# A change to a kernel

A Trainium2 kernel in raw Bass. Each change is traced through the code before it is run; then its result is given, and at the end why.

## The inputs

From the reference program:

~~~python
D_MODEL = 1024
BATCH = 1
SEQ = 256
DEPTH = 1
DEC_BATCH = 8
DEC_SEQ = 1
PAST_LEN = 2048
PAGE_SIZE = 128
D_MIX = D_MODEL
CONV_CH = D_MIX // 2
CONV_WIDTH = 31
GDN_HEADS = 4
GDN_DK = 128
GDN_DV = 128
GDN_QK = GDN_HEADS * GDN_DK
GDN_V = GDN_HEADS * GDN_DV
QKV_CH = 2 * GDN_QK + GDN_V
SHORT_CONV = 4
GDN_CHUNK = 64
N_MEM = 256
X_HEADS = 4
X_HEAD_DIM = D_MODEL // X_HEADS
N_EXPERTS = 32
TOP_K = 4
D_EXPERT = D_MODEL
SWIGLU_LIMIT = 7.0
SWIGLU_ALPHA = 1.702
NORM_EPS = 1e-6
OFF_QKV = 2 * CONV_CH
OFF_Z = OFF_QKV + QKV_CH
OFF_A = OFF_Z + GDN_V
OFF_B = OFF_A + GDN_HEADS
P_IN = OFF_B + GDN_HEADS
kernel_name = 'hymba_conformer_gdn_moe_step'
~~~

The reference program's inputs, by name, type and shape:

~~~text
x_prompt: float32 [1, 256, 1024]
mem_prompt: float32 [1, 256, 1024]
x_sample: float32 [8, 1, 1024]
state_conformer_conv: float32 [1, 8, 30, 512]
state_gdn_conv: float32 [1, 8, 3, 1536]
state_gdn: float32 [1, 8, 4, 128, 128]
cache_mem_k: float32 [1, 8, 256, 4, 256]
cache_mem_v: float32 [1, 8, 256, 4, 256]
w_in: float32 [1, 1024, 3080]
b_glu: float32 [1, 1024]
w_dw: float32 [1, 31, 512]
b_dw: float32 [1, 512]
ln_g: float32 [1, 512]
ln_b: float32 [1, 512]
w_sc: float32 [1, 4, 1536]
a_log: float32 [1, 4]
dt_bias: float32 [1, 4]
g_onorm: float32 [1, 128]
w_out: float32 [1, 1024, 1024]
g_mix: float32 [1, 1024]
g_xattn: float32 [1, 1024]
g_mem: float32 [1, 1024]
w_xq: float32 [1, 1024, 1024]
w_mk: float32 [1, 1024, 1024]
w_mv: float32 [1, 1024, 1024]
w_xo: float32 [1, 1024, 1024]
g_moe: float32 [1, 1024]
w_router: float32 [1, 1024, 32]
b_router: float32 [1, 32]
w_gu: float32 [1, 32, 1024, 2048]
b_gu: float32 [1, 32, 2048]
w_dn: float32 [1, 32, 1024, 1024]
b_dn: float32 [1, 32, 1024]
g_final: float32 [1024]
~~~

## The kernel

This version passes the check below. Parts that the changes do not touch are left out, as marked.

~~~python
import math
from contextlib import ExitStack
import concourse.bass as bass
from concourse import mybir
ALU = mybir.AluOpType
ACT = mybir.ActivationFunctionType
AX = mybir.AxisListType
F32 = mybir.dt.float32
I32 = mybir.dt.int32
U32 = mybir.dt.uint32
P = 128
def pre_moe_jobs(levels, sample_groups):
# ... lines 13 to 54 left out
def bass_hymba_step(nc, a, outs):
# ... lines 56 to 58 left out
    (y_prompt, y_sample, o_conf_p, o_short_p, o_gdn_p, o_mem_k, o_mem_v, o_conf_s, o_short_s, o_gdn_s) = outs
    TP = x_prompt.shape[1]
    TS = x_sample.shape[0]
    T = TP + TS
    D = x_prompt.shape[2]
    KT = D // P
    NT = TP // P
    H = st_gdn.shape[2]
    BH = TS * H
    E = w_gu.shape[1]
# ... lines 69 to 78 left out
    SLOTS = 64
    RANKED = SLOTS - x_sample.shape[0]
    EPS = 1e-6
    SCATTER_BANKS = (7, 6, 0, 1)
    ADD_ORDER = [4 * (n % 2) + n // 2 for n in range(8)]
    GROUP = 4
    NG = BH // GROUP
    ROWS = [(0, 0, P), (1, P, P), (2, TP, TS)]
    with ExitStack() as ctx:
        def sb(name, shape, dt=F32):
            t = ctx.enter_context(nc.sbuf_tensor(name, shape, dt))
            return t[tuple(slice(None) for _ in shape)]
        sems = {}
        def sem(name):
            if name not in sems:
                sems[name] = ctx.enter_context(nc.semaphore(name))
            return sems[name]
# ... lines 96 to 102 stand in the diff
            return bank[job(key) % 8]
        def open_bank(pe, key):
            n = job(key)
            if key not in TAIL and n >= 8:
                pe.wait_ge(sem(f"drained{n % 8}"), n // 8)
        def uses(key):
            n = job(key)
            if key in TAIL:
                return sum(1 for m in range(N_PRE) if m % 8 == n % 8) + 1
            return n // 8 + 1
        def filled(ins, key):
            ins.then_inc(sem(f"filled{job(key) % 8}"), 1)
# ... lines 115 to 118 left out
        def wait_drained(eng, *key):
            eng.wait_ge(sem(f"drained{job(key) % 8}"), uses(key))
        ring = sb("ring", [P, 12, 2048])
        region_m = sb("region_m", [P, 8192])
        region_p = sb("region_p", [P, 10560])
        scratch = ring[:, 8:12, :].rearrange("p s n -> p (s n)")
# ... lines 125 to 127 left out
        ident = sb("ident", [P, P])
        tri = sb("tri", [P, P])
        tri_strict = sb("tri_strict", [P, P])
        ones = sb("ones", [P, P])
        iota = sb("iota", [P, 2 * SLOTS])
        par = sb("par", [P, 2, P])
        xT = sb("xT", [P, KT, T])
        hT = sb("hT", [P, KT, T])
        mix = sb("mix", [P, KT, T])
        rn = sb("rn", [P, 2, T])
        folded = sb("folded", [P, T])
        fold = sb("fold", [P, E])
        sig = sb("sig", [P, 2, T])
        wab = sb("wab", [P, KT, E])
        iota_s = wab.rearrange("p k n -> p (k n)")[:, 0:2 * SLOTS]
        own_slot = wab.rearrange("p k n -> p (k n)")[:, 2 * SLOTS:2 * SLOTS + E]
        wr = sb("wr", [P, KT, E])
        br_bc = sb("br_bc", [P, E])
        small = sb("small", [P, 512])
        eps_t = sb("eps_t", [P, 4])
        inv_len = carve(region_m, 0, 2 * H * T, "p (f t) -> p f t", f=2 * H)
        x_tok = carve(region_m, 0, 3 * D, "p (t d) -> p t d", t=3)
        xn_tok = carve(region_m, 3 * D, 3 * D, "p (t d) -> p t d", t=3)
# ... lines 151 to 159 left out
        mix_sq = mix
        def tiles(base, at):
            return [carve(base, at + c * 512, 512, "p (h n) -> p h n", h=H) for c in range(NT)]
# ... lines 163 to 175 left out
        mem_tok = carve(region_p, 3204, 2 * D, "p (t d) -> p t d", t=2)
        mk_tok = carve(region_m, 4096, 2 * D, "p (t d) -> p t d", t=2)
        mv_tok = carve(region_m, 6144, 2 * D, "p (t d) -> p t d", t=2)
        qT = carve(region_p, 0, KT * T, "p (c t) -> p c t", c=KT)
        oT = carve(region_p, 2112, KT * T, "p (c t) -> p c t", c=KT)
        probs = carve(region_p, 4224, 2048, "p (t h m) -> p t h m", t=NT, h=XH)
        pT = carve(region_p, 6272, 2048, "p (h u t) -> p h u t", h=XH, u=2)
        q_bc = carve(region_p, 6272, 4096, "p (s n) -> p s n", s=4)
        kv = [v.rearrange("p (t d) -> p t d", t=2)
              for v in [ring[:, 8 + i, :] for i in range(4)] + [region_m[:, 4096:6144]]]
        NKV = len(kv)
        s_sc = sb("s_sc", [P, 2, BH])
# ... lines 188 to 192 left out
        s_prod = [carve(region_p, 2112 + 512 * m, 512) for m in range(2)]
        v_blocks = carve(region_p, 5252, 8 * P, "p (r n) -> p r n", r=8)
        s_pr = mix[0:BH, 0, 0:NMEM]
        q_s = mix[0:TS, 2:6, :].rearrange("p a b -> p (a b)")[:, 0:D]
        s_attn_rows = mix[:, 2:4, :].rearrange("p a b -> p (a b)")[:, 0:512]
# ... lines 198 to 204 stand in the diff
        lg_rep = carve(region_p, 3200, 3 * (E + 4), "p (t e) -> p t e", t=3)
        top8 = carve(region_p, 3328, 24, "p (t e) -> p t e", t=3)
        key8 = carve(region_p, 3360, 24, "p (t e) -> p t e", t=3)
        mask = carve(region_p, 3392, 3 * E, "p (t e) -> p t e", t=3)
        gate = carve(region_p, 3488, 3 * E, "p (t e) -> p t e", t=3)
        posm = carve(region_p, 3584, 3 * E, "p (t e) -> p t e", t=3)
        neg_top = carve(region_p, 3680, 4)
        gsum = carve(region_p, 3688, 4)
        cmax = carve(region_p, 3696, 8)
        sel = carve(region_p, 4000, 3 * SLOTS, "p (t s) -> p t s", t=3)
        gsel = carve(region_p, 4192, 3 * P, "p (t s) -> p t s", t=3)
        scat = carve(region_p, 4576, T)
        one_hot = carve(region_p, 4840, SLOTS)
        hg_rows = carve(region_p, 4904, 512)
        xg = carve(region_p, 5416, 512)
        xl = carve(region_p, 5928, 512)
        sg = carve(region_p, 6440, 512)
        act_rows = carve(region_p, 6952, 512)
        y_rows = carve(region_p, 7464, 512)
# ... lines 224 to 231 stand in the diff
        for name, n in (("mix", 8), ("xattn", 8), ("mem", 8), ("moe", 8), ("b_glu", 8),
                        ("b_dw", CF), ("ln_g", CF), ("ln_b", CF), ("onorm", 1), ("w_sc", SC * QF)):
            PR[name] = at
            at += n
        PAR_ROWS = at
# ... lines 237 to 282 left out
        def wslot(g):
            return ring[:, 2 * (g % 4):2 * (g % 4) + 2, :].rearrange("p s n -> p (s n)").rearrange(
                "p (k n) -> p k n", k=KT)
        block = ctx.enter_context(nc.Block())
        PIECES = 6
        NSLOT = 8
        UNROLL = 4
# ... lines 290 to 293 left out
        EXTRA = NSLOT
        extra = [v.rearrange("p a b -> p (a b)")[:, 0:2 * D] for v in (hT, mix)]
        def slot_of(n, first):
            return n if first and n <= EXTRA else (n - 1) % NSLOT
        def piece_slot(j):
            if j < 6:
                return ring[:, 2 * j:2 * j + 2, :].rearrange("p s n -> p (s n)")
            return region_m[:, 4096 * (j - 6):4096 * (j - 5)]
        def gu_rows(j, v):
            return extra[v] if j == EXTRA else piece_slot(j)[:, 2 * v * D:2 * (v + 1) * D]
        def landed(q, n):
            return 48 * q + 16 * ((n - 1) // NSLOT + 1)
        def landed_first(n):
            return 32 if n == EXTRA else 16 if n < EXTRA else 16 * ((n - 1) // NSLOT + 1)
        @block.sync
        def _(sp):
# ... lines 310 to 331 left out
            for g, (_, w, c0) in enumerate(GROUPS):
# ... lines 333 to 343 left out
                if g == 7:
# ... lines 345 to 349 left out
                    for c in range(NT):
# ... lines 351 to 359 left out
            for n in (0, 1, 4, 5, 6, 7, 2, 3):
# ... lines 361 to 369 left out
                sp.dma_start(piece_slot(n), piece_src(n // PIECES, n % PIECES)).then_inc(sem(f"piece{n}"), 16)
            for i in range(6):
                wait_filled(sp, "h_tok", i)
            wait_filled(sp, "s_attn_t")
            src = piece_src(EXTRA // PIECES, EXTRA % PIECES)
            for v in range(2):
                sp.dma_start(extra[v], src[:, 2 * v * D:2 * (v + 1) * D]).then_inc(sem(f"piece{EXTRA}"), 16)
            for n in range(EXTRA + 1, PIECES * UNROLL):
# ... lines 378 to 394 stand in the diff
            pool.memset(ident[:, :], 0.0)
            pool.memset(tri[:, :], 1.0)
            pool.memset(tri_strict[:, :], 1.0)
            pool.memset(masks, 0.0)
# ... lines 399 to 403 left out
            pool.iota(iota[:, :], [[0, 2], [1, SLOTS]], 1, 0, allow_small_or_imprecise_dtypes=True).then_inc(
                sem("const0"), 1)
            pool.wait_ge(sem("const0"), 1)
            pool.memset(iota[:, :].rearrange("p (u s) -> p u s", u=2)[:, :, RANKED:SLOTS], -1e6)
            pool.affine_select(out=ident[:, :], in_=ident[:, :], compare_op=ALU.not_equal, fill=1.0, base=0,
# ... lines 409 to 414 left out
            for j in range(4):
                ins = pool.tensor_copy(pick[:, j, :, :].rearrange("p k h -> p (k h)"), ident[:, 33 * j:33 * j + 29:4])
# ... lines 417 to 429 left out
            pool.dma_start(o_conf_s[0, :, 0:HC - 1, :], st_conf[0, :, 1:HC, :]).then_inc(sem("stores"), 16)
            pool.dma_start(o_short_s[0, :, 0:HS - 1, :], st_short[0, :, 1:HS, :]).then_inc(sem("stores"), 16)
            wait_filled(pool, "ab")
            pool.iota(own_slot, [[0, E]], RANKED + 1, 1, allow_small_or_imprecise_dtypes=True)
            pool.iota(iota_s, [[0, 2], [1, SLOTS]], 1, 0, allow_small_or_imprecise_dtypes=True).then_inc(
                sem("sample_slots"), 1)
            pool.wait_ge(sem("sample_slots"), 1)
            pool.memset(iota_s.rearrange("p (u s) -> p u s", u=2)[:, :, 0:RANKED], -1e6).then_inc(
# ... lines 438 to 454 left out
            for t in range(2):
                for hf in range(2):
                    wait_drained(pool, "mk", 2 * hf + t)
# ... lines 458 to 461 left out
            for b in range(TS):
                if b >= 4:
                    pool.wait_ge(sem("k_used"), b - 3)
                pool.dma_start(q_bc[:, b % 4, :], q_scratch[b:b + 1, :].to_broadcast([P, D])).then_inc(
# ... lines 466 to 469 left out
            for d in range(8):
                wait_drained(pool, "attn", d)
            wait_filled(pool, "s_attn", 1)
            pool.dma_start(bias_sb[0:E, :], b_gu[0, :, 0:D]).then_inc(sem("biases_in"), 16)
# ... lines 474 to 485 stand in the diff
                open_bank(pe, key)
                pe.wait_ge(sem(f"group{g % 4}"), 16 * (g // 4 + 1))
                w = wslot(g)
                for k in range(KT):
# ... lines 490 to 494 left out
            def token_sums(key, sq, s, copies):
                open_bank(pe, key)
                pe.wait_ge(sem(s), 1)
                for t in range(NT):
                    pe.matmul(ps(key)[:, 2 * t:2 * t + 2], sq[:, t * P:(t + 1) * P], ones[:, 0:2], start=True, stop=True)
                for j in range(copies):
                    m = pe.matmul(ps(key)[32 * j:32 * j + 32, 2 * NT:2 * NT + 2], sq[:, TP:TP + 32], ones[:, 0:2],
                                  start=True, stop=True)
                filled(m, key)
            def column_sums(key, sq, n, width):
                open_bank(pe, key)
                for i, k in enumerate(range(n)):
# ... lines 507 to 516 left out
            def fold_rows(key, src, n):
# ... lines 518 to 520 left out
                for t, r0, m in ROWS:
                    ins = pe.matmul(ps(key)[0:m, n * t:n * t + n], folded[:, r0:r0 + m], fold[:, 0:n], start=True,
# ... lines 523 to 525 left out
            def stay_busy(dst, n, r=4):
                for _ in range(n):
                    pe.matmul(dst[:, 0:r * P].rearrange("p (r n) -> p r n", r=r), ones[:, :],
                              ones[:, :].unsqueeze(1).to_broadcast([P, r, P]), start=True, stop=True)
            pe.wait_ge(sem("ones_set"), 1)
            for key in sorted(JOB, key=JOB.get):
# ... lines 532 to 535 left out
                if kind == "gmix":
# ... lines 537 to 539 left out
                    filled(pe.transpose(ps(key)[:, 0:8], rows[0:8, 0, :], ident[0:8, 0:8]), key)
                elif kind == "param":
# ... lines 542 to 545 left out
                    filled(pe.transpose(ps(key)[:, 0:n], rows[0:n, key[1], :], ident[0:n, 0:n]), key)
                elif kind in ("xn_t", "x_t"):
# ... lines 548 to 550 left out
                    for t, r0, m in ROWS:
                        if key == ("xn_t", 0):
                            pe.wait_ge(sem(f"xn{t}"), 1)
                        ins = pe.transpose(ps(key)[:, r0:r0 + m], rows_in[0:m, t, c * P:(c + 1) * P], ident[0:m, 0:m])
# ... lines 555 to 852 left out
                elif kind == "s_prob_t":
                    open_bank(pe, key)
                    pe.wait_ge(sem("s_probs"), 1)
                    for m in range(2):
                        ins = pe.transpose(ps(key)[:, m * BH:(m + 1) * BH], s_pr[:, m * P:(m + 1) * P],
                                           ident[0:BH, 0:BH])
# ... lines 859 to 874 left out
                elif kind == "s_attn_t":
                    open_bank(pe, key)
                    wait_drained(pe, "s_attn", 1)
                    for n in range(4):
                        ins = pe.transpose(ps(key)[:, n * P:(n + 1) * P], s_attn_rows[:, n * P:(n + 1) * P],
                                           ident[:, :])
# ... lines 881 to 894 left out
                elif kind == "h_tok":
                    t, hf = divmod(key[1], 2)
                    _, r0, m = ROWS[t]
                    open_bank(pe, key)
                    for u in range(4):
                        ins = pe.transpose(ps(key)[0:m, u * P:(u + 1) * P], hT[:, 4 * hf + u, r0:r0 + m], ident[:, :])
# ... lines 901 to 914 left out
            def halves(n, lhs, rhs0, rhs1, start, stop):
                for u, rhs in ((0, rhs0), (1, rhs1)):
                    ins = pe.matmul(bank[n][u * SLOTS:(u + 1) * SLOTS, :], lhs, rhs, start=start, stop=stop)
                return ins
            def gather(i, last):
                pe.wait_ge(sem("sel_ready"), i + 1)
                pe.wait_ge(sem("hg_rows_ready"), i + 1)
                for t, r0, m in ROWS[0:last + 1]:
                    ins = halves(2, sel[0:m, t, :], h_tok[0:m, t, 0:512], h_tok[0:m, t, 512:1024], t == 0, t == last)
                ins.then_inc(sem("gathered"), 1)
            def turn(n, dst_bank, s):
                for c in range(4):
                    ins = pe.transpose(bank[dst_bank][:, c * P:(c + 1) * P], n[:, c * P:(c + 1) * P], ident[:, :])
                ins.then_inc(sem(s), 1)
            def turn_gathered(i):
# ... lines 930 to 953 stand in the diff
                        pe.wait_ge(sem("scat_added"), 8 * i + (n - 2))
                    pe.matmul(bank[SCATTER_BANKS[n % 4]][:, 0:T], y_rows[u * SLOTS:(u + 1) * SLOTS, c * P:(c + 1) * P],
                              scat[u * SLOTS:(u + 1) * SLOTS, :], start=True, stop=True).then_inc(
                        sem("scattered"), 1)
            gather(0, 2)
            stay_busy(bank[4], 3, 1)
# ... lines 960 to 986 stand in the diff
                    n = PIECES * u + s
                    j = slot_of(n, first)
                    pe.wait_ge(sem(f"piece{j}"), landed_first(n) if first else landed(q, n))
                    w = piece_slot(j)
                    for v in range(4):
                        ins = halves(5, act_t[:, v, (s - 4) * SLOTS:(s - 3) * SLOTS],
                                     w[:, v * D:v * D + 512], w[:, v * D + 512:(v + 1) * D],
                                     False, s == 5 and v == 3)
# ... lines 995 to 1035 stand in the diff
                act.dma_start(dst, src).then_inc(sem(s), 16)
            load(rows[PR["mix"]:PR["mix"] + 8, 0, :], g_mix[0].rearrange("(c p) -> c p", p=P), "gmix_in")
            load(short_rows, st_short[0].rearrange("b j c -> (b j) c"), "short_in")
            load(dtb, dt_bias[0:1, :].to_broadcast([P, H]), "ab_par")
            load(alog, a_log[0:1, :].to_broadcast([P, H]), "ab_par")
# ... lines 1041 to 1053 left out
            def gain_and_square(kind, d, gain, sq, h_sem, sq_sem):
                wait_drained(act, kind, d)
                act.mul(hT[:, d, :], xT[:, d, :], pcol(gain, d)).then_inc(sem(h_sem), 1)
                act.activation(sq[:, d * T:(d + 1) * T], xT[:, d, :], ACT.Square).then_inc(sem(sq_sem), 1)
            def token_roots(key, n, dst, s, bias):
                wait_filled(act, *key)
                link(act.activation(dst[0:n, :], ps(key)[0:n, 0:6:2], ACT.Ln, bias=eps_t[0:n, 0:1], scale=1.0 / D))
                drained(act.activation(dst[0:n, :], dst[0:n, :], ACT.Exp, scale=-0.5, bias=bias), key)
# ... lines 1062 to 1068 left out
            link(act.activation(x_rs, x_ss, ACT.Ln, bias=eps_t[:, 0:1], scale=1.0 / D))
# ... lines 1070 to 1073 left out
            for c in range(1, 8, 2):
                wait_filled(act, "xn_t", c)
                drained(act.mul(hT[:, c, :], ps(("xn_t", c))[:, 0:T], pcol("mix", c)), ("xn_t", c))
# ... lines 1077 to 1091 left out
            def tail_g(j):
                wait_filled(act, "tail_g", j)
                drained(act.copy(tail_g_rows[j], ps(("tail_g", j))[0:HS + TS, :]), ("tail_g", j))
            for f in range(QF):
                wait_filled(act, "qkv", f)
                drained(act.copy(u_raw[:, f, HS:HS + T], ps(("qkv", f))[:, 0:T]), ("qkv", f))
                if f == 1:
                    softplus_parts()
                if 1 <= f <= 8:
                    wait_filled(act, "x_t", f - 1)
                    drained(act.copy(xT[:, f - 1, :], ps(("x_t", f - 1))[:, 0:T]), ("x_t", f - 1))
                if f in (6, 10):
                    tail_g(f // 4 - 1)
                if f == 4:
                    for j in range(2):
                        wait_filled(act, "conv_hist", j)
                        drained(act.copy(conv_hist[:, 2 * j:2 * j + 2].rearrange("p f b j -> p (f b j)"),
# ... lines 1109 to 1111 left out
            def z_copy(i):
                wait_filled(act, "z", i)
                drained(act.copy(zg[:, i, :], ps(("z", i))[:, 0:T]), ("z", i))
# ... lines 1115 to 1128 left out
            for c in range(NT):
                wait_filled(act, "beta_row", c)
                drained(act.copy(beta_row[c].rearrange("p h n -> p (h n)"), ps(("beta_row", c))[:, :]),
# ... lines 1132 to 1151 left out
            for key in order[JOB[("inv_t", 0, 0)]:JOB[("mk", 0)]]:
                if key[0] == "inv_x":
                    lv, c = key[1:]
                    wait_filled(act, *key)
                    drained(act.copy(inv_x[c].rearrange("p h n -> p (h n)"), ps(key)[:, :]), key)
# ... lines 1157 to 1160 left out
                elif key[0] == "tail_c":
                    wait_filled(act, "tail_c")
                    drained(act.copy(tail_rows[0:HC + TS, :], ps(("tail_c",))[0:HC + TS, :]), ("tail_c",))
                elif key[0] == "s_krow":
                    wait_filled(act, "s_krow")
                    drained(act.copy(k_row, ps(("s_krow",))[:, 0:P]), ("s_krow",))
                elif key[0] == "s_decay":
# ... lines 1168 to 1170 left out
                    drained(act.copy(s_beta, ps(("s_decay",))[:, BH:2 * BH]), ("s_decay",))
                elif key[0] == "s_read":
                    m = key[1]
                    wait_filled(act, "s_read", m)
                    drained(act.copy(s_prod[m], ps(("s_read", m))[:, :]), ("s_read", m))
# ... lines 1176 to 1178 left out
                elif key[0] == "v_new":
                    c = key[1]
                    wait_filled(act, "v_new", c)
                    drained(act.copy(v_new[c].rearrange("p h n -> p (h n)"), ps(("v_new", c))[:, :]), ("v_new", c))
# ... lines 1183 to 1192 left out
            for j in range(4):
                hf, t = divmod(j, 2)
                wait_filled(act, "mk", j)
                drained(act.mul(mk_tok[:, t, hf * 512:(hf + 1) * 512], ps(("mk", j))[:, :], m_rs[:, t:t + 1]),
                        ("mk", j))
            wait_drained(act, "s_rd")
            for h in range(H):
                wait_drained(act, "o_t", 1)
                act.activation(mix[:, h, :], mix[:, H + h, :], ACT.Square).then_inc(sem("o_sq"), 1)
            for h in range(H):
                wait_filled(act, "o_norm", h)
                drained(act.activation(mix[:, h, :], ps(("o_norm", h))[:, 0:T], ACT.Ln, bias=eps_t[:, 0:1],
# ... lines 1205 to 1207 left out
            act.activation(mix[:, 0:H, :], mix[:, 0:H, :], ACT.Exp, scale=-0.5).then_inc(sem("o_inv_root"), 1)
            def mv_copy(j):
                hf, t = divmod(j, 2)
                wait_filled(act, "mv", j)
                drained(act.mul(mv_tok[:, t, hf * 512:(hf + 1) * 512], ps(("mv", j))[:, :], m_rs[:, t:t + 1]),
                        ("mv", j))
            for j in range(4):
                wait_filled(act, "mk_t", j)
                drained(act.copy(mkT[:, 2 * j:2 * j + 2, :].rearrange("p a b -> p (a b)"), ps(("mk_t", j))[:, :]),
# ... lines 1217 to 1224 left out
            for f in range(CF):
                act.activation(mix[:, f, :], conv[:, f, :], ACT.Silu, scale=pcol("ln_g", f),
# ... lines 1227 to 1238 left out
            for d in range(8):
                wait_filled(act, "xq", d)
                drained(act.copy(qT[:, d, :], ps(("xq", d))[:, 0:T]), ("xq", d))
# ... lines 1242 to 1256 left out
            for t in range(2):
                for hp in range(2):
                    wait_filled(act, "prob_t", t, hp)
                    drained(act.copy(pT[:, 2 * hp:2 * hp + 2, :, t * P:(t + 1) * P],
# ... lines 1261 to 1263 left out
            drained(act.copy(s_attn_rows, ps(("s_attn", 0))[:, :]), ("s_attn", 0))
# ... lines 1265 to 1267 left out
            drained(act.copy(folded, ps(("logits",))[:, 0:T]), ("logits",))
            wait_filled(act, "moe_norm")
            link(act.activation(x3_rs[:, 0:2], ps(("moe_norm",))[:, 0:4:2], ACT.Ln, bias=eps_t[:, 0:1], scale=1.0 / D))
            link(act.activation(x3_rs[0:TS, 2:3], ps(("moe_norm",))[0:TS, 4:5], ACT.Ln, bias=eps_t[0:TS, 0:1],
                                scale=1.0 / D))
# ... lines 1273 to 1275 left out
            for i in range(6):
                t, hf = divmod(i, 2)
                m = ROWS[t][2]
                wait_filled(act, "h_tok", i)
                drained(act.mul(h_tok[0:m, t, hf * 512:(hf + 1) * 512].rearrange("p (s v q) -> p s v q", s=2, v=2),
                                ps(("h_tok", i))[0:m, :].rearrange("p (s q v) -> p s v q", s=2, v=2),
                                x3_rs[0:m, t:t + 1]), ("h_tok", i))
                if i == 3:
                    act.wait_ge(sem("top8"), 1)
# ... lines 1285 to 1293 stand in the diff
            def gathered_columns(i, n):
                act.wait_ge(sem("hg_t"), i + 1)
                act.copy(hg.rearrange("p c (u s) -> p (c u) s", u=2)[:, :, 0:n],
                         bank[3][:, :].rearrange("p (c s) -> p c s", s=SLOTS)[:, :, 0:n]).then_inc(sem("hg_ready"), 1)
# ... lines 1298 to 1317 stand in the diff
                link(act.activation(f_rs[0:m, t:t + 1], f_sum[0:m, t:t + 1], ACT.Ln, bias=eps_t[0:m, 0:1],
                                    scale=1.0 / D))
                act.activation(f_rs[0:m, t:t + 1], f_rs[0:m, t:t + 1], ACT.Exp, scale=-0.5).then_inc(sem("f_rs"), 1)
            def final_squares(t, hf):
                m = ROWS[t][2]
                i = 2 * t + hf
                wait_filled(act, "y_t", i)
# ... lines 1325 to 1328 left out
                act.activation(squared, ps(("y_t", i))[0:m, :],
# ... lines 1330 to 1340 left out
        def _(dve):
# ... lines 1342 to 1346 left out
            def add_squares(sq, k, s):
                dve.wait_ge(sem(f"{s}_sq"), k + 1)
                ins = dve.tensor_tensor(sq[:, 0:T], sq[:, 0:T], sq[:, k * T:(k + 1) * T], ALU.add)
# ... lines 1350 to 1358 left out
            dve.tensor_tensor_reduce(xn_tok[0:TS, 2, :], x_tok[0:TS, 2, :], x_tok[0:TS, 2, :], 1.0, 0.0, ALU.mult,
                                     ALU.add, x_ss[0:TS, 2:3]).then_inc(sem("x_ss"), 1)
            dve.wait_ge(sem("x1_in"), 16)
            dve.tensor_tensor_reduce(xn_tok[:, 1, :], x_tok[:, 1, :], x_tok[:, 1, :], 1.0, 0.0, ALU.mult, ALU.add,
# ... lines 1363 to 1375 left out
            for c in range(0, 8, 2):
                wait_filled(dve, "xn_t", c)
                drained(dve.tensor_scalar(hT[:, c, :], ps(("xn_t", c))[:, 0:T], pcol("mix", c), None, ALU.mult),
# ... lines 1379 to 1381 left out
            dve.tensor_reduce(fold, ident[:, :].rearrange("p (c n) -> p n c", n=E), AX.X, ALU.add).then_inc(
# ... lines 1383 to 1388 left out
            def decay_inputs():
# ... lines 1390 to 1396 left out
                dve.tensor_tensor(tt_, ab[:, :, 0:4], dtb.unsqueeze(1).to_broadcast([P, 3, H]), ALU.add).then_inc(
# ... lines 1398 to 1487 left out
            def conv_some(n):
                for f, j in conv_steps[:n]:
# ... lines 1490 to 1508 left out
                    else:
                        dve.tensor_scalar(sample, sample, pcol("b_dw", f), None, ALU.add).then_inc(
# ... lines 1511 to 1582 left out
            drained(dve.tensor_tensor(mix[:, H:2 * H, TP:T], s_o.rearrange("p (b h) -> p h b", b=TS),
                                      s_kq.rearrange("p (b h) -> p h b", b=TS), ALU.add), ("s_rd",))
            def o_rows(c):
                wait_filled(dve, "o_t", c)
                drained(dve.tensor_copy(mix[:, H:2 * H, c * P:(c + 1) * P], by_head(("o_t", c))), ("o_t", c))
# ... lines 1588 to 1615 left out
            dve.scalar_tensor_tensor(out=mix[:, H:2 * H, :], in0=mix[:, H:2 * H, :], scalar=pcol("onorm", 0),
                                     in1=mix[:, 0:H, :], op0=ALU.mult, op1=ALU.mult).then_inc(sem("o_scaled"), 1)
# ... lines 1618 to 1627 left out
            dve.tensor_tensor(mix[:, H:2 * H, :], mix[:, H:2 * H, :], zg, ALU.mult).then_inc(sem("mix_gdn"), 1)
            def add_to_x(kind, d):
                wait_filled(dve, kind, d)
                drained(dve.tensor_tensor(xT[:, d, :], xT[:, d, :], ps((kind, d))[:, 0:T], ALU.add), (kind, d))
# ... lines 1632 to 1685 left out
            drained(dve.tensor_tensor(s_attn_rows, s_attn_rows, ps(("s_attn", 1))[:, :], ALU.add), ("s_attn", 1))
# ... lines 1687 to 1690 left out
            for q in range(2):
                for e in range(2):
                    h = 2 * q + e
                    ins = dve.tensor_reduce(oT[:, 2 * h:2 * h + 2, TP:T], v[:, e, :, :, q, :, h].rearrange(
                        "p u m b -> p u b m"), AX.X, ALU.add)
            drained(ins, ("s_attn_t",))
            dve.memset(y_rows, 0.0).then_inc(sem("y_ready"), 1)
            dve.memset(hg_rows, 0.0).then_inc(sem("hg_rows_ready"), 1)
            dve.memset(hg, 0.0).then_inc(sem("hg_ready"), 1)
            dve.memset(xl, 0.0).then_inc(sem("gu_read"), 1)
            dve.memset(act_t, 0.0).then_inc(sem("scat_added"), 1)
# ... lines 1702 to 1708 left out
            link(dve.tensor_copy(sel[0:TS, 2, RANKED:SLOTS], ident[0:TS, 0:TS]))
# ... lines 1710 to 1713 left out
            for t, _, m in ROWS:
                ins = dve.scalar_tensor_tensor(out=lg[0:m, t, 0:E], in0=ps(("logits_t",))[0:m, t * E:(t + 1) * E],
                                               scalar=x3_rs[0:m, t:t + 1], in1=br_bc[0:m, :], op0=ALU.mult,
                                               op1=ALU.add)
# ... lines 1718 to 1728 left out
            dve.tensor_tensor(posm[:, 2, :], own_slot[:, :], mask[:, 2, :], ALU.mult)
            dve.wait_ge(sem("gate_exp"), 3)
            link(dve.tensor_tensor(gate, gate, mask, ALU.mult))
            link(dve.tensor_reduce(gsum[:, 0:3], gate, AX.X, ALU.add))
# ... lines 1733 to 1738 left out
            link(dve.scalar_tensor_tensor(out=posm[:, 0:2, :], in0=pp[:, 0:2 * E].rearrange("p (t e) -> p t e", t=2),
                                          scalar=1.0, in1=mask[:, 0:2, :], op0=ALU.add, op1=ALU.mult))
            drained(dve.tensor_reduce(cmax[:, 0:1], pp[:, 3 * E:4 * E], AX.X, ALU.max), ("position",))
# ... lines 1742 to 1744 left out
            def select(e, i):
                for t in range(2):
                    ins = dve.tensor_scalar(sel[:, t, :], iota[:, 0:SLOTS], posm[:, t, bass.ds(e, 1)], None,
                                            ALU.is_equal)
                ins.then_inc(sem("sel_ready"), 1)
            def select_gates(e, i):
                for t in range(3):
                    ins = dve.tensor_scalar(gsel[:, t, :], (iota, iota, iota_s)[t][:, :], posm[:, t, bass.ds(e, 1)],
                                            gate[:, t, bass.ds(e, 1)], ALU.is_equal, ALU.mult)
                ins.then_inc(sem("gsel_ready"), 1)
            def add_rows(i):
                for n in range(8):
                    d = ADD_ORDER[n]
                    dve.wait_ge(sem("scattered"), 8 * i + (n + 1))
                    dve.tensor_tensor(xT[:, d, :], xT[:, d, :], bank[SCATTER_BANKS[n % 4]][:, 0:T], ALU.add).then_inc(
                        sem("scat_added"), 1)
            def expert_column(e):
                dve.tensor_copy(one_hot, fold[:, bass.ds(e, 1)].to_broadcast([P, SLOTS])).then_inc(sem("one_hot"), 1)
            select(0, 0)
            expert_column(0)
            link(dve.tensor_scalar(posm[:, :, E - 1], posm[:, :, E - 1], float(RANKED), None, ALU.add))
            wait_drained(dve, "position")
            link(dve.tensor_scalar(cmax[:, 1:2], cmax[:, 0:1], float(RANKED), 1.0, ALU.is_gt, ALU.add))
            for b in range(2, 5):
                link(dve.scalar_tensor_tensor(out=cmax[:, b:b + 1],
                                              in0=cmax[:, 0:1], scalar=float(RANKED * b), in1=cmax[:, b - 1:b],
# ... lines 1771 to 1789 stand in the diff
                dve.wait_ge(sem("gu_read"), i + 2)
                dve.wait_ge(sem("glu_clipped"), i + 1)
                dve.scalar_tensor_tensor(out=xl, in0=xl, scalar=1.0, in1=xg, op0=ALU.add,
                                         op1=ALU.mult).then_inc(sem("glu_step"), 1)
                dve.wait_ge(sem("glu_step"), i + 1)
# ... lines 1795 to 1804 stand in the diff
                dve.wait_ge(sem("f_ss"), 2 * t + 2)
                dve.tensor_tensor(f_sum[0:m, t:t + 1], f_ss[0:m, 2 * t:2 * t + 1], f_ss[0:m, 2 * t + 1:2 * t + 2],
                                  ALU.add).then_inc(sem("f_sum"), 1)
            def final_rows(t):
                m = ROWS[t][2]
                dve.wait_ge(sem("f_rs"), t + 1)
                for hf in range(2):
                    key = ("y_t", 2 * t + hf)
                    drained(dve.scalar_tensor_tensor(out=y_out[0:m, t, hf * 512:(hf + 1) * 512], in0=ps(key)[0:m, :],
                                                     scalar=f_rs[0:m, t:t + 1], in1=g_bc[0:m, hf * 512:(hf + 1) * 512],
# ... lines 1815 to 1827 left out
def kernel(**inputs):
# ... lines 1829 to 1838 left out
    outs = [nc.dram_tensor(f"out_{i}", s, _mybir.dt.float32, kind="ExternalOutput").ap()
            for i, s in enumerate(_OUTS)]
# ... lines 1841 to 1843 left out
~~~

## The check

Each version is built for the chip and then run in the instruction-level simulator with its race detector on. The run must end, and the outputs must be finite and agree with the reference within bounds. A version can fail by a data race, a semaphore race, a deadlock, NaN or inf, wrong values, a read of memory that it has not written, or a refusal by the build. The simulator fills memory that was never written with NaN and refuses most reads of bytes that still belong to an earlier tile.

## Change 1, to the kernel above

~~~diff
--- before.py
+++ after.py
@@ -96,7 +96,7 @@
         bank = [ctx.enter_context(nc.psum_tensor(f"bank{i}", [P, 512], F32)) for i in range(8)]
         JOB = {key: n for n, key in enumerate(pre_moe_jobs(LEVELS, NG))}
         N_PRE = len(JOB)
-        TAIL = {("y_t", i): b for i, b in enumerate((2, 3, 4, 5, 7, 6))}
+        TAIL = {("y_t", i): b for i, b in enumerate((2, 3, 7, 4, 6, 0))}
         def job(key):
             return (N_PRE + (-N_PRE) % 8 + TAIL[key]) if key in TAIL else JOB[key]
         def ps(key):
@@ -198,7 +198,7 @@
         s_pT = mix[:, 6:8, :].rearrange("p a b -> p (a b)")[:, 0:2 * TS * BH].rearrange("p (m b c) -> p m b c", m=2, b=TS)
         x2_sq = carve(region_p, 2112, KT * T)
         x3_sq = carve(region_p, 0, KT * T)
-        g_bc = ring[:, 2 * ((24 - 4 - 1) % 8), 0:D]
+        g_bc = mix.rearrange("p a b -> p (a b)")[:, 0:D]
         h_tok = carve(region_p, 0, 3 * D, "p (t d) -> p t d", t=3)
         y_out = carve(region_p, 0, 3 * D, "p (t d) -> p t d", t=3)
         lg = carve(region_p, 3072, 3 * (E + 4), "p (t e) -> p t e", t=3)
@@ -224,8 +224,9 @@
         hg = carve(region_p, 7976, 512, "p (c m) -> p c m", c=4)
         act_t = carve(region_p, 8488, 512, "p (c m) -> p c m", c=4)
         bias_sb = carve(region_p, 9000, D)
-        n_items_i = sb("n_items_i", [P, 1], I32)
         n_quads_i = sb("n_quads_i", [P, 1], I32)
+        last_quad_i = sb("last_quad_i", [P, 1], I32)
+        last_item_i = sb("last_item_i", [P, 1], I32)
         q_scratch = nc.dram_tensor("q_scratch", (TS, D), F32, kind="Internal").ap()
         PR = {}
         at = 0
@@ -378,17 +379,22 @@
                 j = slot_of(n, True)
                 sp.wait_ge(sem("piece_used"), n - NSLOT if n <= 2 * NSLOT else n - NSLOT + 1)
                 sp.dma_start(piece_slot(j), piece_src(n // PIECES, n % PIECES)).then_inc(sem(f"piece{j}"), 16)
-            sp.wait_ge(sem("routed"), 2)
+            sp.wait_ge(sem("routed"), 3)
             nq = sp.value_load(n_quads_i[0:1, 0:1], min_val=E // UNROLL, max_val=5 * E // UNROLL)
-            n_items = sp.value_load(n_items_i[0:1, 0:1], min_val=E, max_val=5 * E)
             with sp.Fori(1, nq) as q:
                 e0 = (q * UNROLL) % E
                 for n in range(PIECES * UNROLL):
                     j = slot_of(n, False)
                     sp.wait_ge(sem("piece_used"), PIECES * UNROLL * q + (n - NSLOT + 1))
                     sp.dma_start(piece_slot(j), piece_src(e0 + n // PIECES, n % PIECES)).then_inc(sem(f"piece{j}"), 16)
-            sp.wait_ge(sem("gu_done"), n_items)
+            sp.wait_ge(sem("piece_used"), EXTRA + 1)
             sp.dma_start(g_bc, g_final.rearrange("(o n) -> o n", o=1).to_broadcast([P, D])).then_inc(sem("g_bc_in"), 16)
+            for t, r0, m in ROWS:
+                wait_drained(sp, "y_t", 2 * t)
+                wait_drained(sp, "y_t", 2 * t + 1)
+                dst = y_prompt[0, r0:r0 + P, :] if t < 2 else y_sample[:, 0, :]
+                sp.dma_start(dst, y_out[0:m, t, :]).then_inc(sem("y_stored"), 16)
+            sp.wait_ge(sem("y_stored"), 16 * 3)
         @block.gpsimd
         def _(pool):
             pool.memset(ones[:, :], 1.0).then_inc(sem("ones_set"), 1)
@@ -474,12 +480,6 @@
             pool.dma_start(bias_sb[E:2 * E, :], b_gu[0, :, D:2 * D]).then_inc(sem("biases_in"), 16)
             pool.dma_start(bias_sb[2 * E:3 * E, :], b_dn[0]).then_inc(sem("biases_in"), 16)
             pool.wait_ge(sem("stores"), 32)
-            for t, r0, m in ROWS:
-                wait_drained(pool, "y_t", 2 * t)
-                wait_drained(pool, "y_t", 2 * t + 1)
-                dst = y_prompt[0, r0:r0 + P, :] if t < 2 else y_sample[:, 0, :]
-                pool.dma_start(dst, y_out[0:m, t, :]).then_inc(sem("stores"), 16)
-            pool.wait_ge(sem("stores"), 16 * 5)
         @block.tensor
         def _(pe):
             def project(key, g, f, src, width, ready=None):
@@ -930,24 +930,23 @@
                 pe.wait_ge(sem("hg_rows_ready"), i + 2)
                 pe.wait_ge(sem("hg_ready"), i + 1)
                 turn(hg_rows, 3, "hg_t")
-            def turn_gates(i):
+            def turn_gates(i, n=6):
                 pe.wait_ge(sem("gsel_ready"), i + 1)
-                pe.wait_ge(sem("scat_added"), 8 * i + 1)
                 for t, r0, m in ROWS:
-                    ins = pe.transpose(bank[6][:, r0:r0 + m], gsel[0:m, t, :], ident[0:m, 0:m])
+                    ins = pe.transpose(bank[n][:, r0:r0 + m], gsel[0:m, t, :], ident[0:m, 0:m])
                 ins.then_inc(sem("scat_t"), 1)
             def add_bias(n, r, start, stop):
                 for u in range(2):
                     ins = pe.matmul(bank[n][u * SLOTS:(u + 1) * SLOTS, :], one_hot[r * E:(r + 1) * E, :],
                                     bias_sb[r * E:(r + 1) * E, u * 512:(u + 1) * 512], start=start, stop=stop)
                 return ins
-            def scatter(i, part, item):
+            def scatter(i, part):
                 if part == 0:
                     pe.wait_ge(sem("scat_sb"), i + 1)
                     pe.wait_ge(sem("y_ready"), i + 1)
                 for n in range(4 * part, 4 * part + 4):
                     u, c = n % 2, n // 2
-                    if n == 2 and item:
+                    if n == 2:
                         pe.wait_ge(sem("glu_clipped"), i + 1)
                         pe.wait_ge(sem("gu_read"), i + 2)
                     if n >= 4:
@@ -960,27 +959,26 @@
             turn_gathered(0)
             stay_busy(bank[4], 3, 1)
             pe.wait_ge(sem("biases_in"), 16 * 3)
-            def weights(q, u, first):
-                i = UNROLL * q + u
+            def place_free(i):
                 pe.wait_ge(sem("gu_read"), i + 1)
                 pe.wait_ge(sem("scat_added"), 8 * i + 1)
                 pe.wait_ge(sem("hg_ready"), i + 2)
-                for s in range(4):
-                    n = PIECES * u + s
-                    j = slot_of(n, first)
-                    pe.wait_ge(sem(f"piece{j}"), landed_first(n) if first else landed(q, n))
-                    for v in range(2):
-                        x_k = hg[:, 2 * (s % 2) + v, (s // 2) * SLOTS:(s // 2 + 1) * SLOTS]
-                        w = gu_rows(j, v)
-                        for g in range(2):
-                            ins = halves(g, x_k, w[:, g * D:g * D + 512], w[:, g * D + 512:(g + 1) * D],
-                                         s == 0 and v == 0, False)
-                    ins.then_inc(sem("piece_used"), 1)
+            def weights(q, u, first, s, stop=False):
+                n = PIECES * u + s
+                j = slot_of(n, first)
+                pe.wait_ge(sem(f"piece{j}"), landed_first(n) if first else landed(q, n))
+                for v in range(2):
+                    x_k = hg[:, 2 * (s % 2) + v, (s // 2) * SLOTS:(s // 2 + 1) * SLOTS]
+                    w = gu_rows(j, v)
+                    for g in range(2):
+                        ins = halves(g, x_k, w[:, g * D:g * D + 512], w[:, g * D + 512:(g + 1) * D],
+                                     s == 0 and v == 0, stop and v == 1 and g == 0)
+                ins.then_inc(sem("piece_used"), 1)
+            def biases(i, stop):
                 pe.wait_ge(sem("one_hot"), i + 1)
                 pe.wait_ge(sem("y_ready"), i + 1)
                 add_bias(5, 2, True, False)
-                add_bias(0, 0, False, True)
-                add_bias(1, 1, False, True).then_inc(sem("gu_done"), 1)
+                add_bias(0, 0, False, stop)
             def second_weights(q, u, first):
                 pe.wait_ge(sem("act_t_ready"), UNROLL * q + u + 1)
                 for s in range(4, 6):
@@ -995,41 +993,71 @@
                     ins.then_inc(sem("piece_used"), 1)
             def item(q, u, first):
                 i = UNROLL * q + u
-                weights(q, u, first)
+                place_free(i)
+                for s in range(4):
+                    weights(q, u, first, s)
+                biases(i, True)
+                add_bias(1, 1, False, True).then_inc(sem("gu_done"), 1)
                 turn_gates(i)
                 gather(i + 1, 1)
-                scatter(i, 0, True)
+                scatter(i, 0)
                 turn_gathered(i + 1)
                 pe.wait_ge(sem("act_ready"), i + 1)
                 turn(act_rows, 4, "act_turned")
-                scatter(i, 1, True)
+                scatter(i, 1)
                 second_weights(q, u, first)
             for u in range(UNROLL):
                 item(0, u, True)
-            pe.wait_ge(sem("routed"), 2)
-            n_items = pe.value_load(n_items_i[0:1, 0:1], min_val=E, max_val=5 * E)
-            nq = pe.value_load(n_quads_i[0:1, 0:1], min_val=E // UNROLL, max_val=5 * E // UNROLL)
-            with pe.Fori(1, nq) as q:
+            pe.wait_ge(sem("routed"), 3)
+            last_quad = pe.value_load(last_quad_i[0:1, 0:1], min_val=E // UNROLL - 1, max_val=5 * E // UNROLL - 1)
+            with pe.Fori(1, last_quad) as q:
                 for u in range(UNROLL):
                     item(q, u, False)
-            turn_gates(n_items)
-            scatter(n_items, 0, False)
-            scatter(n_items, 1, False)
-            pe.wait_ge(sem("hg_ready"), n_items + 2)
-            for n, d in enumerate(ADD_ORDER):
-                pe.wait_ge(sem("scat_added"), 8 * n_items + (n + 2))
-                hf, u = divmod(d, 4)
-                for t, r0, m in ROWS[0:NT]:
+            for u in range(UNROLL - 1):
+                item(last_quad, u, False)
+            u = UNROLL - 1
+            last = last_quad * UNROLL + u
+            def residual_rows(t, hf):
+                _, r0, m = ROWS[t]
+                for k in range(4):
+                    pe.matmul(ps(("y_t", 2 * t + hf))[0:m, k * P:(k + 1) * P], xT[:, 4 * hf + k, r0:r0 + m],
+                              ident[:, :], start=(k == 0), stop=False)
+            def scatter_rows(t, stop):
+                _, r0, m = ROWS[t]
+                for hf in range(2):
                     key = ("y_t", 2 * t + hf)
-                    ins = pe.transpose(ps(key)[:, u * P:(u + 1) * P], xT[:, d, r0:r0 + m], ident[:, :])
-                    if u == 3:
+                    ins = pe.matmul(ps(key)[0:m, :], scat[hf * SLOTS:(hf + 1) * SLOTS, r0:r0 + m],
+                                    y_rows[hf * SLOTS:(hf + 1) * SLOTS, :], start=False, stop=stop)
+                    if stop:
                         filled(ins, key)
-            t, r0, m = ROWS[NT]
+            place_free(last)
+            weights(last_quad, u, False, 0)
+            weights(last_quad, u, False, 1)
+            turn_gates(last)
             for hf in range(2):
-                key = ("y_t", 2 * t + hf)
-                for u in range(4):
-                    ins = pe.transpose(ps(key)[0:m, u * P:(u + 1) * P], xT[:, 4 * hf + u, r0:r0 + m], ident[:, :])
-                filled(ins, key)
+                residual_rows(0, hf)
+            weights(last_quad, u, False, 2)
+            for hf in range(2):
+                residual_rows(1, hf)
+            biases(last, False)
+            weights(last_quad, u, False, 3, True)
+            add_bias(1, 1, False, True).then_inc(sem("gu_done"), 1)
+            pe.wait_ge(sem("scat_sb"), last + 1)
+            scatter_rows(0, False)
+            scatter_rows(1, False)
+            residual_rows(2, 0)
+            pe.wait_ge(sem("glu_clipped"), last + 1)
+            pe.wait_ge(sem("gu_read"), last + 2)
+            pe.wait_ge(sem("act_ready"), last + 1)
+            turn(act_rows, 1, "act_turned")
+            residual_rows(2, 1)
+            scatter_rows(2, False)
+            second_weights(last_quad, u, False)
+            turn_gates(last + 1, 1)
+            pe.wait_ge(sem("scat_sb"), last + 2)
+            pe.wait_ge(sem("y_ready"), last + 2)
+            for t in range(3):
+                scatter_rows(t, True)
         @block.scalar
         def _(act):
             def load(dst, src, s):
@@ -1285,9 +1313,9 @@
                     for t2 in range(3):
                         act.activation(gate[:, t2, :], lg[:, t2, 0:E], ACT.Exp, bias=neg_top[:, t2:t2 + 1]).then_inc(
                             sem("gate_exp"), 1)
-            def scatter_matrix(i):
+            def scatter_matrix(i, n):
                 act.wait_ge(sem("scat_t"), i + 1)
-                act.copy(scat, bank[6][:, 0:T]).then_inc(sem("scat_sb"), 1)
+                act.copy(scat, bank[n][:, 0:T]).then_inc(sem("scat_sb"), 1)
             def gathered_rows(i):
                 act.wait_ge(sem("gathered"), i + 1)
                 act.copy(hg_rows, bank[2][:, :]).then_inc(sem("hg_rows_ready"), 1)
@@ -1298,20 +1326,29 @@
             act.preload_act_table(ACT.Sigmoid)
             gathered_rows(0)
             gathered_columns(0, SLOTS)
-            act.wait_ge(sem("routed"), 2)
-            n_items = act.value_load(n_items_i[0:1, 0:1], min_val=E, max_val=5 * E)
-            with act.Fori(0, n_items) as i:
-                scatter_matrix(i)
+            act.wait_ge(sem("routed"), 3)
+            last = act.value_load(last_item_i[0:1, 0:1], min_val=E - 1, max_val=5 * E - 1)
+            def sigmoid(i):
                 act.wait_ge(sem("glu_clipped"), i + 1)
                 act.activation(sg, xg, ACT.Sigmoid, scale=1.702).then_inc(sem("sigmoid"), 1)
+            def act_columns(i, n):
+                act.wait_ge(sem("act_turned"), i + 1)
+                act.copy(act_t.rearrange("p c m -> p (c m)"), bank[n][:, :]).then_inc(sem("act_t_ready"), 1)
+            with act.Fori(0, last) as i:
+                scatter_matrix(i, 6)
+                sigmoid(i)
                 gathered_rows(i + 1)
                 gathered_columns(i + 1, RANKED)
-                act.wait_ge(sem("act_turned"), i + 1)
-                act.copy(act_t.rearrange("p c m -> p (c m)"), bank[4][:, :]).then_inc(sem("act_t_ready"), 1)
+                act_columns(i, 4)
                 act.wait_ge(sem("piece_used"), PIECES * i + PIECES)
                 act.copy(y_rows, bank[5][:, :]).then_inc(sem("y_ready"), 1)
-            scatter_matrix(n_items)
+            scatter_matrix(last, 6)
+            sigmoid(last)
             ln_exp_table()
+            act_columns(last, 1)
+            scatter_matrix(last + 1, 1)
+            act.wait_ge(sem("piece_used"), PIECES * last + PIECES)
+            act.copy(y_rows, bank[5][:, :]).then_inc(sem("y_ready"), 1)
             def final_root(t):
                 m = ROWS[t][2]
                 act.wait_ge(sem("f_sum"), t + 1)
@@ -1771,19 +1808,10 @@
                                               op0=ALU.is_gt, op1=ALU.add))
             dve.tensor_scalar(n_quads_i[:, :], cmax[:, 4:5], float(E // UNROLL), None, ALU.mult).then_inc(
                 sem("routed"), 1)
-            dve.tensor_scalar(n_items_i[:, :], cmax[:, 4:5], float(E), None, ALU.mult).then_inc(sem("routed"), 1)
-            dve.wait_ge(sem("routed"), 2)
-            n_items = dve.value_load(n_items_i[0:1, 0:1], min_val=E, max_val=5 * E)
-            with dve.Fori(0, n_items) as i:
-                prev = (i + (E - 1)) % E
-                nxt = (i + 1) % E
-                select_gates(prev, i)
-                dve.wait_ge(sem("gsel_ready"), i + 1)
-                dve.tensor_scalar(posm[:, :, bass.ds(prev, 1)], posm[:, :, bass.ds(prev, 1)], -float(RANKED), None,
-                                  ALU.add).then_inc(sem("pos_moved"), 1)
-                dve.wait_ge(sem("pos_moved"), i + 1)
-                dve.wait_ge(sem("gathered"), i + 1)
-                select(nxt, i + 1)
+            for dst, n in ((last_quad_i, E // UNROLL), (last_item_i, E)):
+                dve.tensor_scalar(dst[:, :], cmax[:, 4:5], float(n), -1.0, ALU.mult, ALU.add).then_inc(
+                    sem("routed"), 1)
+            def activate(i):
                 dve.wait_ge(sem("gu_done"), i + 1)
                 dve.tensor_scalar(xg, bank[0][:, :], 7.0, None, ALU.min).then_inc(sem("glu_clipped"), 1)
                 dve.tensor_scalar(xl, bank[1][:, :], 7.0, -7.0, ALU.min, ALU.max).then_inc(sem("gu_read"), 1)
@@ -1795,10 +1823,24 @@
                 dve.wait_ge(sem("sigmoid"), i + 1)
                 dve.tensor_tensor(act_rows.rearrange("p (v q) -> p q v", v=4), xl.rearrange("p (q v) -> p q v", v=4),
                                   sg.rearrange("p (q v) -> p q v", v=4), ALU.mult).then_inc(sem("act_ready"), 1)
+            dve.wait_ge(sem("routed"), 3)
+            last = dve.value_load(last_item_i[0:1, 0:1], min_val=E - 1, max_val=5 * E - 1)
+            with dve.Fori(0, last) as i:
+                prev = (i + (E - 1)) % E
+                nxt = (i + 1) % E
+                select_gates(prev, i)
+                dve.wait_ge(sem("gsel_ready"), i + 1)
+                dve.tensor_scalar(posm[:, :, bass.ds(prev, 1)], posm[:, :, bass.ds(prev, 1)], -float(RANKED), None,
+                                  ALU.add).then_inc(sem("pos_moved"), 1)
+                dve.wait_ge(sem("pos_moved"), i + 1)
+                dve.wait_ge(sem("gathered"), i + 1)
+                select(nxt, i + 1)
+                activate(i)
                 expert_column(nxt)
                 add_rows(i)
-            select_gates((n_items + (E - 1)) % E, n_items)
-            add_rows(n_items)
+            select_gates(E - 2, last)
+            activate(last)
+            select_gates(E - 1, last + 1)
             dve.wait_ge(sem("g_bc_in"), 16)
             def final_sum(t):
                 m = ROWS[t][2]
~~~

### Trace

1. The hunks, in order.
 - `TAIL` banks become 2,3,7,4,6,0.
 - `g_bc` moves from ring to `mix`.
 - `n_items_i` becomes `last_quad_i` and `last_item_i`.
 - SP waits `routed` 3, loads `g_bc` after `piece_used`, and stores y on `y_stored`.
 - Pool loses the y stores.
 - PE: `turn_gates(i, n)` drops its own wait, `scatter` drops a flag, and `weights` is split into `place_free`, `weights`, `biases`.
 - PE: the last item is peeled, with `residual_rows` and `scatter_rows` accumulating y in PSUM.
 - ACT peels the last item, using banks 6 and 1.
 - DVE factors out `activate`, shortens its loop, and drops the last `add_rows`.

2. Trip counts. `last_quad = 8c-1` and `last_item = 32c-1`, where c is `cmax[:,4:5]`. For c=1 PE runs four static items (0..3), then q=1..6 (4..27), then q=7 with u=0..2 (28..30), then the peeled 31. ACT and DVE loop 0..30 and peel 31. SP loops q=1..7, so it loads every piece. `routed` is raised once by `n_quads_i` and twice by the new `for`, making 3, and all waits ask 3. The I32 results are exact and inside the `value_load` bounds. All four engines agree.

3. Can `turn_gates` overwrite bank 6 too soon, having lost `scat_added` 8*i+1? In both callers with n=6, `place_free(i)` comes earlier on PE with exactly that wait. The value is 1 (the `act_t` memset) plus 8 per `add_rows`, so 8*31+1=249 is reached after `add_rows(30)`. This also means xT is complete through the contribution of item 29, and banks 7, 6, 0, 1 have been read.

4. Banks for the residual.
 - Banks 2 and 3 (`y_t` 0,1): `place_free(31)` waits `hg_ready` 33. The memset gives 1 and `gathered_columns(0..31)` gives 32 more, total 33; ACT copied bank 2 before that. Free.
 - Bank 7 (`y_t` 2): free by step 3.
 - Bank 4 (`y_t` 3): the last reader is `act_columns(30, 4)`, and PE waited `act_t_ready` 31 in `second_weights`. Free.
 - Bank 6 (`y_t` 4): `turn_gates(31)` fills it, ACT copies it out, PE waits `scat_sb` 32, and only then runs `residual_rows(2, 0)`. Ordered.
 - Bank 0 (`y_t` 5): `glu_clipped` 32 precedes `residual_rows(2, 1)`, and DVE's read of bank 0 makes that increment. Ordered.

5. Bank 1 has three lives: the product that DVE reads into `xl`, `turn(act_rows, 1)`, `turn_gates(last + 1, 1)`. The first ends at `gu_read` 33 (1 + 32 from `activate(0..31)`), which PE waits. The second is copied by `act_columns(last, 1)`; `second_weights` waits `act_t_ready` 32 before the third write. ACT reads the third after `scat_t` 33, and PE writes bank 1 no more. It closes.

6. Does the split bias order break accumulation? Banks 0 and 1 start at `s == 0 and v == 0`. Bank 0 takes the bias before piece 3 and stops at v=1, g=0; bank 1 stops in `add_bias(1, 1, False, True)`, whose increment is `gu_done`. PE matmuls complete in program order, so bank 0 is finished by then. Bank 5 opens in `biases` after `y_ready` 32 = 1 + 31 copies, so ACT has evacuated it. `one_hot` 32 = `expert_column(0)` + 31. Sound.

7. PSUM flags of y. `residual_rows` uses `start=(k == 0)` and writes four disjoint 128-column blocks. Per the Trainium skill's PSUM page, the first clears the whole bank's bits on the written quadrants, so k=1..3 overwrite and later `scatter_rows` add. No other group opens in those banks between. With m=8 the clear covers quadrant 0, the only one written later. `stop=True` comes on the final scatter only, and `filled` with it.

8. Values. `xT[:, 4*hf+k, rows]` as stationary with `ident` gives tokens × features, the same as the former transpose. The old scatter used u=n%2, c=n//2 and d=4u+c, so half u of `y_rows` carries features 512u onward; `scatter_rows` uses the rows `hf*SLOTS` of both `scat` and `y_rows` for `y_t` 2t+hf. Matching. Shapes: K=64 from partition 0 or 64 on both operands, N=512, one bank, legal. Within the y accumulation each bank meets only one 64-row tile besides the K=128 residual.

9. Which items are added? `scatter_rows(.., False)` uses `y_rows` of item 30 with `select_gates(E-2, last)`; loop trip i=31 would have given prev=30=E-2. The final one uses E-1 and item 31. Positions: trip i lowers prev, so E-1 is lowered at i=0 (undoing the initial +RANKED) and again at i=32 and so on for larger c; the E-2 decrement omitted at the end has no later reader. Every item is added once, through t=0..2 in both passes.

10. Buffer reuse at the end. `gsel`: `select_gates(E-1, last+1)` follows `activate(last)`, which waits `gu_done` 32, incremented on PE after `turn_gates(31)`; the old reader is done. `gsel_ready` reaches 33. `scat`: ACT rewrites it after `scat_t` 33, later on PE than all `scatter_rows(.., False)`. `y_rows`: ACT rewrites after `piece_used` 6*31+6=192, again after those reads. PE then waits `scat_sb` 33 and `y_ready` 33; the totals are 33 and 33.

11. Cycle in the peeled part? PE gives `gu_done`; DVE clips, ACT applies sigmoid, DVE gives `act_ready`; PE turns; ACT gives `act_t_ready`; PE runs the second weights and `turn_gates(32, 1)`; ACT copies `scat` and `y_rows`. `scatter_matrix(last, 6)` comes first on ACT and its `scat_t` 32 precedes `gu_done` on PE. `scat_sb` 32 needs nothing later. No cycle. SP's largest ring wait, 24*7+16=184, is met before PE needs the last pieces.

12. `g_bc` in `mix`: the last printed MoE user is piece 8, `extra[1]`. PE counts pieces in order 0..8, so `piece_used` 9 means piece 8 was read. The 1024 columns fit in 8*264=2112. DVE waits `g_bc_in` 16 before use.

13. Stores. Pool's two remaining DMAs give 32, which it still waits. SP waits both drained halves for each t, then issues three DMAs and waits 48 on `y_stored`, which only they raise. `uses(key)` follows the new bank numbers, each bank held by one tail key.

14. `squared` in `final_squares`: is it separate from `y_rows` and `scat`, which PE still reads for t=1,2 after `y_t` 0 is filled? Formerly all scatters were over by then. Its definition is left out, so this cannot be settled. `y_out` itself ends at column 3072, below `scat` at 4576.

15. Small operands: `last_quad_i` and `last_item_i` are written before `routed` reaches 3. `ln_exp_table()` now stands after the last Sigmoid and before Copy work, and the skill says copy is in every set.

16. Weighing: every printed count and bank meets its reader. The riskiest new access is the triple use of bank 1, closed by `second_weights`' wait on `act_t_ready`. The residual doubt is the unseen place of `squared`. The forecast is a pass.

Verdict before the run: it passes the check (chance of passing: 77 in 100).

### Result

The version passed the check.

## Why change 1 passed

A near version failed with a data race:

~~~text
PsumBankConflict: PSUM bank conflict (core 0): Activation READ(bank5) and the earlier DVE READ(bank5) both use PSUM bank 5, partitions 0-31, and nothing orders them: the earlier instruction is DVE instruction #1252 and engine Activation is only synchronized with DVE instructions through #1251.
Prior Instruction I-5503 : DVE TensorCopy wait:S[piece_used]>=R[DVE_tmp_5500] out=[dt.float32@region_p_set+7720:[[10560, 128], [1, 256]]] in=[dt.float32@bank5_set+256:[[512, 128], [1, 256]]]  update:S[y_half]++1
[cut]
~~~

From that version to this one:

~~~diff
--- before.py
+++ after.py
@@ -1057,5 +1057,4 @@
             pe.wait_ge(sem("scat_sb"), last + 2)
             pe.wait_ge(sem("y_ready"), last + 2)
-            pe.wait_ge(sem("y_half"), 1)
             for t in range(3):
                 scatter_rows(t, True)
@@ -1350,5 +1349,5 @@
             scatter_matrix(last + 1, 1)
             act.wait_ge(sem("piece_used"), PIECES * last + PIECES)
-            act.copy(y_rows[:, 0:256], bank[5][:, 0:256]).then_inc(sem("y_ready"), 1)
+            act.copy(y_rows, bank[5][:, :]).then_inc(sem("y_ready"), 1)
             def final_root(t):
                 m = ROWS[t][2]
@@ -1843,6 +1842,4 @@
             activate(last)
             select_gates(E - 1, last + 1)
-            dve.wait_ge(sem("piece_used"), PIECES * last + PIECES)
-            dve.tensor_copy(y_rows[:, 256:512], bank[5][:, 256:512]).then_inc(sem("y_half"), 1)
             dve.wait_ge(sem("g_bc_in"), 16)
             def final_sum(t):
~~~

The near version broke at the end of the last item, where `y_rows` is filled from bank 5 just before the closing `scatter_rows(t, True)`. This version leaves that read to one engine. ACT waits `piece_used` at `PIECES * last + PIECES` and runs `act.copy(y_rows, bank[5][:, :])`; PE reads `y_rows` only after `y_ready` reaches `last + 2`.

The near version split the copy. ACT took columns 0:256, and DVE took 256:512 with `dve.tensor_copy(y_rows[:, 256:512], bank[5][:, 256:512])`. Both waited for the same `piece_used` value and neither waited for the other, so nothing ordered the two reads. The message names the DVE side as I-5503, writing `region_p` at 7720 (7464 + 256) and incrementing `y_half`, and an Activation READ of bank 5. That read has no printed id, but the split ACT copy fits it.

The rule comes from the message and from the Trainium skill's PSUM page, and they agree: two engines may not use one bank and 32-partition quadrant at once. Reads against reads count, even at disjoint columns. With DVE's read gone, ACT is the only reader after PE's writes, and `piece_used` orders those.

The trace in hindsight. The forecast was right. Steps 6 and 10 carry the case: bank 5 opens after `y_ready` 32 = 1 + 31, and ACT's last copy waits `piece_used` 6*31+6 = 192. Neither says outright that ACT is bank 5's only reader, the point on which the near version failed. Step 16 ranks bank 1's three uses as the riskiest; their waits hold, at `gu_read` 33, `act_t_ready` 32 and `scat_t` 33. Step 14 rests on a left-out line, the definition of `squared`; the pass settles that doubt for the simulator's race detector only, and nothing was run on a chip.

To carry over. When a PSUM evacuation is moved or shared between ScalarE and VectorE, check that accesses to one bank and quadrant are ordered between the engines, even when both only read and their columns are disjoint.
